# A change to a kernel

A Trainium2 kernel in raw Bass. Each change is traced through the code before it is run; then its result is given, and at the end why.

## The inputs

From the reference program:

~~~python
D_MODEL = 1024
BATCH = 1
SEQ = 256
DEPTH = 1
CHUNK = 64
PLE_DIM = 256
EPS = 1e-6
D_SGU = 1024
SGU_BLOCK = 128
SGU_HEADS = 8
SGU_HEAD_DIM = D_SGU // SGU_HEADS
D_CONV = 1024
CONV_WIDTH = 31
D_POOL = 1024
POOL_WINDOWS = (2, 4, 8, 16)
POOL_GROUPS = len(POOL_WINDOWS)
POOL_GROUP_DIM = D_POOL // POOL_GROUPS
N_BRANCH = 3
D_IN = 2 * D_SGU + 2 * D_CONV + D_POOL + N_BRANCH * D_MODEL
SPLITS = (2 * D_SGU, 2 * D_SGU + 2 * D_CONV, 2 * D_SGU + 2 * D_CONV + D_POOL)
D_FF = -(-8 * D_MODEL // (3 * 256)) * 256
HEAD_DIM = 64
N_HEADS_DIL = 8
N_HEADS_SB = 8
D_DIL = N_HEADS_DIL * HEAD_DIM
D_SB = N_HEADS_SB * HEAD_DIM
D_MIX = D_DIL + D_SB
DILATION_PATTERNS = ((128, 1), (512, 4), (2048, 16))
SB_BLOCK = 128
N_GROUPS = 4
EXPERTS_PER_GROUP = 8
N_EXPERTS = N_GROUPS * EXPERTS_PER_GROUP
TOP_K = 2
D_FF_EXPERT = D_MODEL // 2
MOE_BLOCK = 128
NORM_EPS = 1e-6
_drawn_inputs = setup_inputs
def setup_inputs(seed=0):
    out = dict(first_inputs(seed))
    for name, value in second_inputs(seed + 1).items():
        if name != "x":
            out[name + "_2"] = value
    return out
def setup_inputs(seed=0):
    import zlib
    import numpy as np
    out = dict(_drawn_inputs(seed))
    spreads = {}
    factors = {'g_sgu_v': 3.193,
     'b_sgu_v': 8.0,
     'b_dw': 3.369,
     'b_conv_ln': 6.66,
     'b_ada_2': 3.798,
     'g_mix_2': 8.0,
     'g_dil_out_2': 8.0,
     'g_sb_out_2': 8.0,
     'g_ffn_2': 8.0,
     'g_final_2': 2.873}
    for name, (base, spread) in spreads.items():
        noise = np.random.default_rng([zlib.crc32(name.encode()), seed]).standard_normal(out[name].shape)
        drawn = base * np.exp(spread * noise) if base else spread * noise
        out[name] = __import__('jax').numpy.asarray(drawn.astype(out[name].dtype))
    for name, factor in factors.items():
        out[name] = (out[name] * factor).astype(out[name].dtype)
    return out
~~~

## The kernel

This version passes the check below. Parts that the changes do not touch are left out, as marked.

~~~python
from contextlib import ExitStack
import numpy as np
import concourse.bass as bass
from concourse import mybir
F32 = mybir.dt.float32
F32R = mybir.dt.float32r
ALU = mybir.AluOpType
ACTF = mybir.ActivationFunctionType
AX = mybir.AxisListType.X
T = 256
D = 1024
NFF = 22
NE = 32
EPS = 1e-6
WIN = (2, 4, 8, 16)
# ... lines 16 to 18 left out
def constants():
    p = np.arange(128)
    at, parts, n = {}, [], 0
    def put(name, a):
        nonlocal n
        a = np.asarray(a, np.float32).reshape(128, -1)
        at[name] = (n, a.shape[1])
        parts.append(a)
        n += a.shape[1]
# ... lines 28 to 40 left out
    put("invc", np.tile(np.stack([1.0 / np.minimum(np.arange(1, 17), w) for w in WIN]).reshape(1, -1), (128, 1)))
# ... lines 42 to 44 left out
    put("iota", np.tile(np.arange(32)[None], (128, 1)))
    return np.concatenate(parts, 1), at
class Tok:
    def __init__(self, sem, val):
        self.sem, self.val = sem, val
def flat(waits):
    for w in waits:
# ... lines 52 to 55 left out
class Queue:
    def __init__(self, sem, chained):
        self.sem, self.chained, self.n, self.items, self.last = sem, chained, 0, [], None
    def op(self, fn, *waits):
        if self.chained and self.last:
            waits = (*waits, self.last)
        self.n += 1
        self.last = Tok(self.sem, self.n)
        self.items.append((fn, waits, (self.sem, 1)))
        return self.last
    def quiet(self, fn, *waits):
        self.items.append((fn, waits, None))
    def dma(self, dst, src, sem, *waits):
        self.items.append((lambda e: e.dma_start(dst, src), waits, (sem, 16)))
    def wait(self, *waits):
        self.items.append((None, waits, None))
    def emit(self, eng):
        seen = {}
        for fn, waits, inc in self.items:
            need = {}
            for w in flat(waits):
# ... lines 77 to 87 left out
def program(nc, I, out, const_at):
    with ExitStack() as ctx:
# ... lines 90 to 93 left out
        PE, ACT, DVE, POOL, SP = (Queue(sem("s_" + n), n in ("act", "dve", "pool"))
                                  for n in ("pe", "act", "dve", "pool", "sp"))
        sems = {}
        def dsem(name):
            if name not in sems:
                sems[name] = [sem("d_" + name), 0]
            sems[name][1] += 16
            return sems[name][0]
        def dtok(name):
            return Tok(*sems[name])
        ps = [ctx.enter_context(nc.psum_tensor(f"ps{i}", [128, 512], F32)) for i in range(8)]
        ps_free = [[] for _ in range(8)]
        ps_next = [0]
        ps_held = set()
        def bank():
            i = ps_next[0]
            while i in ps_held:
                i = (i + 1) % 8
            ps_next[0] = (i + 1) % 8
            return i
        base = (nc.sbuf_base + 31) // 32 * 32
        def at(name, off, n, dt=F32, parts=128):
            assert base + 4 * (off + n) <= nc.sbuf_usable_end, (name, off, n)
            return nc.alloc_sbuf_tensor_at(name, [parts, n], dt, offset=base + 4 * off)[:, :]
        def cols(w, a, n):
            return w[:, a:a + n].rearrange("(k p) n -> p k n", p=128)
        def k8(t):
            return t.rearrange("p (k n) -> p k n", k=8)
        O_X, O_RAW, O_SPL, O_XA, O_XB, O_AR = 3456, 5504, 15744, 23936, 28032, 32128
        TOP = 53208
        cst_w = const_at["iota"][0] + const_at["iota"][1]
        CST = at("cst", 0, 2056)
        def c_(name):
            o, n = const_at[name]
            return CST[:, o:o + n]
        ident, ones, mean = c_("ident"), c_("ones"), c_("mean")
        X = at("X", O_X, 2048).rearrange("p (t n) -> p t n", t=2)
# ... lines 131 to 133 left out
        SPH = [at(f"sph{i}", O_SPL + 4096 * i, 2048, F32R) for i in range(2)]
        SPLO = [at(f"spl{i}", O_SPL + 4096 * i + 2048, 2048, F32R) for i in range(2)]
        XAH, XAL = (k8(at(n, O_XA + 2048 * i, 2048, F32R)) for i, n in enumerate(("xah", "xal")))
        XBH, XBL = (k8(at(n, O_XB + 2048 * i, 2048, F32R)) for i, n in enumerate(("xbh", "xbl")))
        XA, XB = (XAH, XAL), (XBH, XBL)
        sm_at = [0]
        def small(n):
            a = sm_at[0]
            sm_at[0] += n
            assert sm_at[0] <= 640
            return SM[:, a:a + n]
        names = [0]
        def ar(off, n, k=None):
            names[0] += 1
            v = at(f"ar{names[0]}", O_AR + off, n)
# ... lines 149 to 232 stand in the diff
        for name, n in (("g_mix_pre", 8), ("b_dw", 8), ("g_conv_ln", 8), ("b_conv_ln", 8), ("s_pool", 8),
                        ("g_ffn_pre", 8), ("c_2", 8), ("g_mix_2", 8), ("g_dil_out_2", 4), ("g_sb_out_2", 4)):
            row_at[name] = r
            ACT.dma(rows[r:r + n, 0:128], I[name][0].rearrange("(a b) -> a b", b=128), dsem("rows"))
            r += n
        NR = r
        wdw = I["w_dw"][0].rearrange("k o (c p) -> (k o c) p", p=128)
        for j in range(2):
            ACT.dma(rows[0:124, 128 + 128 * j:256 + 128 * j], wdw[124 * j:124 * j + 124, :], dsem("rows"))
        def col(name, k):
            a = row_at[name] + k
            return COL[:, a:a + 1]
        def tap(k, c):
# ... lines 246 to 261 stand in the diff
            for tt in range(2):
                w = waits[0][tt] if isinstance(waits[0], list) else waits[0]
                t = ACT.op(lambda e, tt=tt: e.activation(tmp, X[:, tt, :], ACTF.Square, accum_out=ss[:, tt:tt + 1]),
                           w, *waits[1:])
            t = rstd(ss, 1.0 / D, t)
# ... lines 267 to 272 stand in the diff
                b = bank()
                for k in range(k0, k0 + 2):
                    for tt in range(2):
                        o = (k - k0) * 256 + tt * 128
                        t = PE.op(lambda e, b=b, o=o, s=src(tt, k): e.transpose(ps[b][:, o:o + 128], s, ident),
                                  *waits, *ps_free[b])
                if not isinstance(dst, tuple):
                    v = ps[b][:, :].rearrange("p (k n) -> p k n", k=2)
                    if (k0 // 2) % 2:
                        c = DVE.op(lambda e, k0=k0, v=v: e.tensor_copy(dst[:, k0:k0 + 2, :], v), t)
                    else:
                        c = ACT.op(lambda e, k0=k0, v=v: e.activation(dst[:, k0:k0 + 2, :], v, ACTF.Copy), t)
# ... lines 285 to 340 stand in the diff
                    ps[b][:, 0:n], x, w, start=(k == 0), stop=(k == nk - 1)), *waits, *ps_free[b])
# ... lines 342 to 376 stand in the diff
        CVO = ar(8432, 2048, 8)
        U = ar(10480, 2048, 8)
        V = ar(12528, 2048, 2)
        ZP = ar(14576, 8 * 272, 8)
        ZC = ar(16752, 8 * 272, 8)
        TMP = ar(18928, 1024)
        TMP2 = ar(19952, 1024)
        ZB = ar(6144, 8 * 272, 8)
# ... lines 385 to 392 stand in the diff
        ACT.dma(BV, I["b_sgu_v"][0].partition_broadcast(128), dsem("gv"))
        mz = POOL.op(lambda e: e.memset(CV[:, :, 0:30], 0.0))
        mz2 = POOL.op(lambda e: e.memset(ZP[:, :, 0:16], 0.0))
        taps = []
        def conv(n):
            for _ in range(min(n, len(taps))):
                taps.pop(0)()
        def glu_unit(c):
            def glu(b, t):
# ... lines 402 to 409 left out
                for k in range(1, 31):
                    taps.append(lambda k=k: DVE.op(lambda e: e.scalar_tensor_tensor(
                        out=CVO[:, c, :], in0=CV[:, c, k:k + 256], scalar=tap(k, c), in1=CVO[:, c, :],
                        op0=ALU.mult, op1=ALU.add)))
                return [m, s]
            return glu
        glu_free = [None, None]
# ... lines 417 to 429 stand in the diff
            fm_unit(XA, [], lambda b, t, n=n: [ACT.op(lambda e: e.activation(
                U[:, 2 * n:2 * n + 2, :], pair(b), ACTF.Gelu_apprx_tanh), t)])
            conv(10)
        t_u = ACT.last
        st, mv = small(24), small(4)
        for tt in range(2):
# ... lines 436 to 439 left out
        for tt in range(2):
# ... lines 441 to 443 left out
        for tt in range(2):
# ... lines 445 to 501 left out
        ps_free[bm] = [t_cc]
        SQ = ar(12528, 2048, 8)
        t_sq = ACT.op(lambda e: e.activation(SQ, CVO, ACTF.Square), t_cc, t_mix)
        def branch(src, br, waits, between=None):
            for n in range(4):
# ... lines 507 to 517 left out
                t = fm_unit(src, waits, ev)
# ... lines 519 to 523 left out
        def variance():
# ... lines 525 to 532 left out
            for c in range(8):
                a = ACT.op(lambda e, c=c: e.activation(CVO[:, c, :], CVO[:, c, :], ACTF.Silu,
                                                       bias=col("b_conv_ln", c), scale=col("g_conv_ln", c)), t)
# ... lines 536 to 553 left out
        t_pm = []
# ... lines 555 to 566 left out
        u.freed.append(t)
        t_brc = branch(XA, 2, t_pm)
        for n in range(4):
            t_cs[n] = split_operand(CVO[:, 2 * n:2 * n + 2, :], XB, 2 * n, 2, t_cs[n], t_bra)
        branch(XB, 1, t_cs)
        GR = ar(10480, 1024)
# ... lines 573 to 588 stand in the diff
        t_az = POOL.op(lambda e: e.memset(ADA, 0.0), t_end1)
        ACT.dma(ADA[0:1, :], I["b_ada_2"], dsem("ada"), t_az)
        def ada(m):
            u = take()
            for k in range(8):
                a = DVE.op(lambda e, u=u, k=k, m=m: e.scalar_tensor_tensor(
                    out=ADA[:, 256 * m:256 * m + 256], in0=k8(u.raw)[:, k, :], scalar=cond[:, k:k + 1],
# ... lines 596 to 669 stand in the diff
            t = PE.op(lambda e, j=j, b=b: e.matmul(ps[b][:, j:j + 1], ADA[:, 128 * j:128 * j + 128], ones[:, 0:1],
                                                   start=True, stop=True), t_ada, *ps_free[b])
        t_mcp = t
        t = DVE.op(lambda e, b=b: e.tensor_copy(MC, ps[b][:, 0:16]), t)
        ps_free[b] = [t]
        t_mc = DVE.op(lambda e: e.scalar_tensor_tensor(out=MC[:, 8:16], in0=MC[:, 8:16], scalar=1.0,
                                                       in1=COL[:, row_at["g_mix_2"]:row_at["g_mix_2"] + 8],
                                                       op0=ALU.add, op1=ALU.mult))
        MR = ADA[:, 2048:6144].rearrange("p (k n) -> p k n", k=4)
        QK = [ar(6144 + 1024 * n, 1024, 4) for n in range(4)]
# ... lines 680 to 702 stand in the diff
            t = PE.op(lambda e, b=b, v=v: e.matmul(ps[b][:, :], ones, v, start=True, stop=True), *ps_free[b], t_ada)
            a = ACT.op(lambda e, b=b, v=v: e.activation(v, ps[b][:, :], ACTF.Copy), t)
            ps_free[b] = [a]
        t_mr = a
        t_in = [DVE.last, ACT.last, PE.last]
        t_qk = {}
        def qk(kind, n):
            dst = QK[("qd", "kd", "qs", "ks").index(kind)]
            fm_unit(XB, hts, lambda b, t: [ACT.op(lambda e: e.activation(
                dst[:, 2 * n:2 * n + 2, :], pair(b), ACTF.Copy), t, t_in)])
# ... lines 713 to 723 stand in the diff
        before, upto = c_("before"), c_("upto")
        S = {}
        def sb_scores(g):
            LA, LB = L4[2 * g], L4[2 * g + 1]
            for h in range(4 * g, 4 * g + 4):
                b = bank()
# ... lines 730 to 766 left out
        def values(P, V_, g, waits):
            b0, b1 = bank(), bank()
            for h in range(4):
                hh, o = (4 * g + h) * 64, h * 64
                PE.quiet(lambda e, h=h, o=o, hh=hh: e.matmul(ps[b0][:, o:o + 64], P[:, h, 0:128],
                                                             V_[:, 0, hh:hh + 64], start=True, stop=True),
                         *waits, *ps_free[b0])
# ... lines 774 to 787 left out
        def di_scores(g):
# ... lines 789 to 804 left out
            for h in range(4):
                for tt, o, n in ((0, 0, 128), (1, 128, 256)):
                    a = ACT.op(lambda e, h=h, tt=tt, o=o, n=n: e.activation(
                        LC[:, h, o:o + n], LC[:, h, o:o + n], ACTF.Exp, bias=mx3[:, tt, hg + h:hg + h + 1],
                        scale=0.125), t)
# ... lines 810 to 850 left out
        di_turn(1)
        di_values(1)
        ss = small(4)
        for n, O in enumerate((OD, OS)):
            for tt in range(2):
                t = ACT.op(lambda e, n=n, O=O, tt=tt: e.activation(TMPA[:, 0:512], O[:, tt, :], ACTF.Square,
# ... lines 857 to 869 stand in the diff
        TMPX = at("tmp4", O_XB, 1024)
        TMPY = at("tmp5", O_XB + 1024, 512)
        t_x4 = []
        for j in range(4):
            tt, nn = j // 2, j % 2
            a = DVE.op(lambda e, b=banks[j], nn=nn: e.tensor_tensor(TMPY, ps[b][:, :],
# ... lines 876 to 884 left out
        ACT.dma(GF2, I["g_ffn_2"][0].partition_broadcast(128), dsem("gf2"), t_at, t_atd)
        ACT.dma(GFI, I["g_final_2"].partition_broadcast(128), dsem("gfi"), t_at, t_atd)
        WR = ar(0, 8 * 36, 8)
        ACT.dma(WR[:, :, 0:4], I["w_group_2"][0].rearrange("(k p) n -> p k n", p=128), dsem("wr"), t_ot)
        ACT.dma(WR[:, :, 4:36], I["w_expert_2"][0].rearrange("(k p) n -> p k n", p=128), dsem("wr"), t_ot)
        H2 = at("h2", O_SPL + 6144, 2048).rearrange("p (t n) -> p t n", t=2)
        HT = k8(at("ht", O_XA, 2048))
# ... lines 892 to 898 left out
        def stream(*pieces):
# ... lines 900 to 902 left out
            for view, src in pieces:
                SP.dma(view(SLOT[i]), src, slot_sem[i], slot_free[i])
# ... lines 905 to 909 left out
        for tt in range(2):
            DVE.op(lambda e, tt=tt: e.tensor_tensor(H2[:, tt, :], H2[:, tt, :], GF2, ALU.mult), *th)
            t = DVE.op(lambda e, tt=tt: e.tensor_tensor(H2[:, tt, :], H2[:, tt, :], MR[:, 1, :], ALU.add))
        hts = to_T(lambda tt, k: H2[:, tt, k * 128:k * 128 + 128], HT, 8, None, t)
        RT = at("RT", 3016, 72).rearrange("p (t n) -> p t n", t=2)
        for tt in range(2):
# ... lines 916 to 942 left out
        hot1, hot2, tmp = (small(64).rearrange("p (t g) -> p t g", t=2) for _ in range(3))
# ... lines 944 to 962 left out
        before, ones = c_("before"), c_("ones")
        PE.quiet(lambda e, b=b: e.matmul(ps[b][:, 0:32], before, AS[:, 0, :], start=True, stop=True), t_as,
                 *ps_free[b])
        PE.quiet(lambda e, b=b: e.matmul(ps[b][:, 32:64], ones, AS[:, 0, :], start=True, stop=False))
# ... lines 967 to 970 left out
        ps_free[b] = [t]
# ... lines 972 to 978 left out
        ps_free[b] = [t]
# ... lines 980 to 997 left out
        def gather(g):
# ... lines 999 to 1010 left out
            done = []
# ... lines 1012 to 1051 left out
        def turn(x):
# ... lines 1053 to 1060 left out
            for tt in range(2):
                v = SW[n][:, tt * 512 + (x % 4) * 128:tt * 512 + (x % 4) * 128 + 128]
                t2 = PE.op(lambda e, b=b, v=v, tt=tt: e.transpose(ps[b][:, 128 + 128 * tt:256 + 128 * tt], v, ident),
# ... lines 1064 to 1073 left out
        def down(x):
# ... lines 1075 to 1077 left out
            bb = [bank(), bank()]
# ... lines 1079 to 1128 left out
        for tt in range(2):
# ... lines 1130 to 1132 left out
        for tt in range(2):
            tg = DVE.op(lambda e, tt=tt: e.tensor_tensor(H2[:, tt, :], H2[:, tt, :], GFI, ALU.mult), dtok("gfi"), *t)
        SP.dma(out[0].rearrange("(t p) d -> p t d", p=128), H2, dsem("out"), tg)
        SP.wait(dtok("out"))
        emit_all()
def general(nc, ctx, I, flag, HT, Y, WL, ring, ps, room):
    TMP, HH = room
    names = ("gpe", "gact", "gdve", "dg", "du", "dd")
    s_pe, s_act, s_dve, s_g, s_u, s_d = sems = [ctx.enter_context(nc.semaphore(n)) for n in names]
    G, U = (ring[n].rearrange("p (k n) -> p k n", k=8) for n in (0, 1))
    W = ring[2].rearrange("p (k n) -> p k n", k=4)
    with nc.If(flag > 0):
        with nc.Fori(0, NE) as x:
            with nc.Block() as block:
                @block.sync
                def _(eng):
# ... lines 1149 to 1152 left out
                def _(eng):
# ... lines 1154 to 1169 left out
                def _(eng):
                    for f in range(4):
                        eng.wait_ge(s_pe, f + 1)
                        eng.activation(TMP[:, f * 256:f * 256 + 256], ps[f][:, 0:256], ACTF.Silu).then_inc(s_act, 1)
                @block.vector
                def _(eng):
# ... lines 1176 to 1179 left out
                    for j in range(4):
                        y = Y[:, j // 2, (j % 2) * 512:(j % 2) * 512 + 512]
                        eng.wait_ge(s_pe, 5 + j)
                        eng.scalar_tensor_tensor(out=y, in0=ps[4 + j][:, :], scalar=WL[:, j // 2, bass.ds(x, 1)],
                                                 in1=y, op0=ALU.mult, op1=ALU.add).then_inc(s_dve, 1)
# ... lines 1185 to 1192 left out
def kernel(**inputs):
# ... lines 1194 to 1196 left out
    arrays, I = {}, {}
    for name in _INS:
        a = np.ascontiguousarray(inputs[name])
        arrays[f"in_{name}"] = a
        I[name] = nc.dram_tensor(f"in_{name}", a.shape, mybir.dt.from_np(a.dtype), kind="ExternalInput").ap()
    cst, at = constants()
    arrays["in_cst"] = cst
    I["cst"] = nc.dram_tensor("in_cst", cst.shape, F32, kind="ExternalInput").ap()
# ... lines 1205 to 1208 left out
~~~

## The check

Each version is built for the chip and then run in the instruction-level simulator with its race detector on. The run must end, and the outputs must be finite and agree with the reference within bounds. A version can fail by a data race, a semaphore race, a deadlock, NaN or inf, wrong values, a read of memory that it has not written, or a refusal by the build. The simulator fills memory that was never written with NaN and refuses most reads of bytes that still belong to an earlier tile.

## Change 1, to the kernel above

~~~diff
--- before.py
+++ after.py
@@ -149,84 +149,94 @@
             return v if k is None else v.rearrange("p (k n) -> p k n", k=k)
         raw_sem = [sem(f"d_raw{i}") for i in range(NRAW)]
         raw_n = [0] * NRAW
-        units, loaded, split_at, took, n_split = [], [0], [0], [0], [0]
-        spl_free = [[], []]
-        lo_engines = []
+        units, took, n_split = [], [0], [0]
+        spl_free, spl_half = [[[], []], [[], []]], [None, None]
         class Unit:
-            def __init__(self, pieces, split, lo):
-                self.pieces, self.split, self.lo, self.freed = pieces, split, lo, []
-        def plan(pieces, split=True, lo="pool"):
-            units.append(Unit(pieces, split, lo))
-        def load_all():
-            for v, u in enumerate(units):
+            def __init__(self, pieces, half, lo):
+                self.pieces, self.half, self.lo, self.freed = pieces, half, lo, []
+        def by_columns(r, h):
+            return k8(r)[:, :, 128 * h:128 * h + 128]
+        def by_rows(r, h):
+            return r[:, 1024 * h:1024 * h + 1024]
+        def plan(pieces, half=by_columns, lo="pool"):
+            units.append(Unit(pieces, half, lo))
+        def load_all(a, b):
+            for v in range(a, b):
+                u = units[v]
                 i = v % NRAW
                 for view, src in u.pieces:
                     SP.dma(view(RAW[i]), src, raw_sem[i], units[v - NRAW].freed if v >= NRAW else None)
                     raw_n[i] += 16
                 u.raw, u.tok = RAW[i], Tok(raw_sem[i], raw_n[i])
         def do_split(u):
-            if not u.split or hasattr(u, "hi"):
+            if not u.half or hasattr(u, "hi"):
                 return
             i = n_split[0] % 2
             n_split[0] += 1
-            u.i = i
-            u.hi, u.lo_ = SPH[i], SPLO[i]
-            w = u.width
-            a = ACT.op(lambda e: e.activation(u.hi[:, 0:w], u.raw[:, 0:w], ACTF.Copy), u.tok, spl_free[i])
+            u.i, u.hi, u.lo_, u.ready = i, SPH[i], SPLO[i], []
             q = POOL if u.lo == "pool" else DVE
-            u.ready = q.op(lambda e: e.tensor_tensor(u.lo_[:, 0:w], u.raw[:, 0:w], u.hi[:, 0:w], ALU.subtract), a)
-            u.freed.append(u.ready)
+            for h in range(2):
+                H, L, R = u.half(u.hi, h), u.half(u.lo_, h), u.half(u.raw, h)
+                free = spl_free[i][h] if spl_half[i] is u.half else [*spl_free[i]]
+                a = ACT.op(lambda e, H=H, R=R: e.activation(H, R, ACTF.Copy), u.tok, free)
+                u.ready.append(q.op(lambda e, H=H, R=R, L=L: e.tensor_tensor(L, R, H, ALU.subtract), a))
+            spl_half[i] = u.half
+            u.freed.append(u.ready[1])
         def take():
             v = took[0]
             took[0] += 1
             do_split(units[v])
-            for n in range(v + 1, min(v + 3, len(units))):
-                if units[n].split:
+            for n in range(v + 1, min(v + 4, len(units))):
+                if units[n].half:
                     do_split(units[n])
                     break
             return units[v]
-        def done(u, tok):
-            spl_free[u.i] = [tok]
-        def whole(w, a):
-            plan([(k8, cols(w, a, 256))])
+        def done(u, h, tok):
+            spl_free[u.i][h] = [tok]
+        def whole(w, a, half=by_columns):
+            plan([(k8, cols(w, a, 256))], half)
         def halves(w, a, b):
             plan([(lambda r: k8(r)[:, :, 0:128], cols(w, a, 128)), (lambda r: k8(r)[:, :, 128:256], cols(w, b, 128))])
         w_in, w_ff, w_ada, w2 = I["w_in"][0], I["w_ffn_in"][0], I["w_ada_2"][0], I["w_in_2"][0]
         for c in range(8):
             halves(w_in, 2048 + 128 * c, 3072 + 128 * c)
-        for a in [1024 + 256 * n for n in range(4)] + [256 * n for n in range(4)] + [4096 + 256 * n for n in range(4)]:
+        for n in range(4):
+            whole(w_in, 1024 + 256 * n, by_rows)
+        for a in [256 * n for n in range(4)] + [4096 + 256 * n for n in range(4)]:
             whole(w_in, a)
         for n in range(12):
             whole(w_in, 5120 + 256 * n)
         for n in range(4):
             whole(I["w_sgu_out"][0], 256 * n)
         plan([(lambda r: r.rearrange("p (g k n) -> p g k n", g=4, k=2),
-               I["w_pool"][0].rearrange("g (k p) n -> p g k n", p=128))], split=False)
-        for name in ("w_pool_out", "w_conv_out", "w_out"):
+               I["w_pool"][0].rearrange("g (k p) n -> p g k n", p=128))], None)
+        for name, half in (("w_pool_out", by_columns), ("w_conv_out", by_columns), ("w_out", by_rows)):
             for n in range(4):
-                whole(I[name][0], 256 * n)
+                whole(I[name][0], 256 * n, half)
+        n_ada = 0
         for c in range(NFF):
             halves(w_ff, 128 * c, 2816 + 128 * c)
-            if c < 20 or True:
-                plan([(k8, cols(w_ada, 256 * c, 256))], split=False)
-        for c in range(NFF, 24):
-            plan([(k8, cols(w_ada, 256 * c, 256))], split=False)
+            for _ in range(2 if c in (6, 13) else 1):
+                plan([(k8, cols(w_ada, 256 * n_ada, 256))], None)
+                n_ada += 1
         for c in range(11):
             plan([(lambda r: r.rearrange("p (k n) -> p k n", k=2),
-                   I["w_ffn_out"][0][256 * c:256 * c + 256, :].rearrange("(k p) n -> p k n", p=128))])
-        plan([(lambda r: r.rearrange("p (k n) -> p k n", k=2), I["w_ple"][0].rearrange("(k p) n -> p k n", p=128))])
+                   I["w_ffn_out"][0][256 * c:256 * c + 256, :].rearrange("(k p) n -> p k n", p=128))], by_rows,
+                 "pool" if c % 2 else "dve")
+        plan([(lambda r: r.rearrange("p (k n) -> p k n", k=2), I["w_ple"][0].rearrange("(k p) n -> p k n", p=128))],
+             by_rows)
         for n in range(4):
-            whole(I["w_ple_gate"][0], 256 * n)
-        for a in (1536, 2048, 2560, 0, 512, 1024):
-            whole(w2, a)
-            whole(w2, a + 256)
+            whole(I["w_ple_gate"][0], 256 * n, by_rows)
+        for a, half in ((1536, by_columns), (2048, by_columns), (2560, by_rows),
+                        (0, by_columns), (512, by_columns), (1024, by_rows)):
+            whole(w2, a, half)
+            whole(w2, a + 256, half)
         for n in range(4):
-            whole(I["w_out_2"][0], 256 * n)
-        for v, u in enumerate(units):
-            u.width = 2048
-            u.lo = "dve" if v > 20 and v % 2 else "pool"
-        SP.dma(X, I["x"][0].rearrange("(t p) d -> p t d", p=128), dsem("x"))
-        SP.dma(CST[:, 0:cst_w], I["cst"], dsem("cst"))
+            whole(I["w_out_2"][0], 256 * n, by_rows)
+        SP.dma(CST[:, 0:128], I["cst"][:, 0:128], dsem("idn"))
+        SP.dma(CST[:, cst_w - 64:cst_w], I["cst"][:, cst_w - 64:cst_w], dsem("idn"))
+        for tt in range(2):
+            SP.dma(X[:, tt, :], I["x"][0, tt * 128:tt * 128 + 128, :], dsem("x"))
         rows = ar(10472, 384)
         row_at = {}
         r = 0
@@ -246,16 +256,20 @@
             a = NR + k * 8 + c
             return COL[:, a:a + 1]
         bank()
-        cst, rws = dtok("cst"), dtok("rows")
+        idn, rws = dtok("idn"), dtok("rows")
+        load_all(0, 2)
         SP.wait(rws)
-        load_all()
-        PE.quiet(lambda e: e.transpose(ps[0][:, 0:NR], rows[0:NR, 0:128], ident[0:NR, 0:NR]), cst, rws)
+        load_all(2, 5)
+        SP.dma(CST[:, 128:cst_w - 64], I["cst"][:, 128:cst_w - 64], dsem("cst"))
+        cst = dtok("cst")
+        load_all(5, len(units))
+        PE.quiet(lambda e: e.transpose(ps[0][:, 0:NR], rows[0:NR, 0:128], ident[0:NR, 0:NR]), idn, rws)
         PE.quiet(lambda e: e.transpose(ps[0][:, NR:NR + 124], rows[0:124, 128:256], ident[0:124, 0:124]))
         t = PE.op(lambda e: e.transpose(ps[0][:, NR + 124:NR + 248], rows[0:124, 256:384], ident[0:124, 0:124]))
         t_col = DVE.op(lambda e: e.tensor_copy(COL[:, 0:NR + 248], ps[0][:, 0:NR + 248]), t)
         ps_free[0] = [t_col]
         def rstd(ss, scale, *waits):
-            t = ACT.op(lambda e: e.activation(ss, ss, ACTF.Sqrt, bias=c_("eps"), scale=scale), cst, *waits)
+            t = ACT.op(lambda e: e.activation(ss, ss, ACTF.Sqrt, bias=c_("eps"), scale=scale), idn, *waits)
             return DVE.op(lambda e: e.reciprocal(ss, ss), t)
         def norm_scaled(dst, tmp, *waits):
             ss = small(2)
@@ -267,6 +281,40 @@
             a = ACT.op(lambda e: e.activation(dst[:, 1, :], X[:, 1, :], ACTF.Copy, scale=ss[:, 1:2]), t)
             t = DVE.op(lambda e: e.tensor_scalar(dst[:, 0, :], X[:, 0, :], ss[:, 0:1], None, ALU.mult), *waits[1:])
             return [a, t]
+        def scale_of(ss, scale, dg, *waits):
+            t = rstd(ss, scale, *waits)
+            return DVE.op(lambda e: e.tensor_scalar(dg, ident, ss, None, ALU.mult), t)
+        def norm_T(dg, tmp, dst, evac, xw, free, put=None):
+            ss = small(2)
+            banks = [bank() for _ in range(4)]
+            for tt in range(2):
+                t = ACT.op(lambda e, tt=tt: e.activation(tmp[:, 0:1024], X[:, tt, :], ACTF.Square,
+                                                         accum_out=ss[:, tt:tt + 1]), xw[tt], free)
+                t = scale_of(ss[:, tt:tt + 1], 1.0 / D, dg[:, 128 * tt:128 * tt + 128], t)
+                for k in range(8):
+                    o = (k % 2) * 256 + tt * 128
+                    p = PE.op(lambda e, b=banks[k // 2], o=o, k=k, tt=tt: e.matmul(
+                        ps[b][:, o:o + 128], X[:, tt, k * 128:k * 128 + 128], dg[:, 128 * tt:128 * tt + 128],
+                        start=True, stop=True), t, *ps_free[banks[k // 2]])
+            return [put(banks[n], 2 * n, p) if put else out_T(banks[n], dst, 2 * n, evac, p) for n in range(4)]
+        def out_T(b, dst, k0, evac, t):
+            hi, lo = dst
+            vs = [(k, ps[b][:, (k - k0) * 256:(k - k0) * 256 + 256], evac(k) if evac else None)
+                  for k in range(k0, k0 + 2)]
+            for k, v, s in vs:
+                if s is None:
+                    a = ACT.op(lambda e, h=hi[:, k, :], v=v: e.activation(h, v, ACTF.Copy), t)
+                else:
+                    a = ACT.op(lambda e, h=hi[:, k, :], v=v, s=s: e.activation(h, v, ACTF.Copy, scale=s), t, t_col)
+            for k, v, s in vs:
+                h, l = hi[:, k, :], lo[:, k, :]
+                if s is None:
+                    d = DVE.op(lambda e, h=h, l=l, v=v: e.tensor_tensor(l, v, h, ALU.subtract), a)
+                else:
+                    d = DVE.op(lambda e, h=h, l=l, v=v, s=s: e.scalar_tensor_tensor(
+                        out=l, in0=v, scalar=s, in1=h, op0=ALU.mult, op1=ALU.subtract), a)
+            ps_free[b] = [d]
+            return d
         def to_T(src, dst, nk, evac, *waits):
             toks = []
             for k0 in range(0, nk, 2):
@@ -285,56 +333,61 @@
                     ps_free[b] = [c]
                     toks.append(c)
                     continue
-                hi, lo = dst
-                vs = [(k, ps[b][:, (k - k0) * 256:(k - k0) * 256 + 256], evac(k) if evac else None)
-                      for k in range(k0, k0 + 2)]
-                for k, v, s in vs:
-                    if s is None:
-                        a = ACT.op(lambda e, h=hi[:, k, :], v=v: e.activation(h, v, ACTF.Copy), t)
-                    else:
-                        a = ACT.op(lambda e, h=hi[:, k, :], v=v, s=s: e.activation(h, v, ACTF.Copy, scale=s), t)
-                for k, v, s in vs:
-                    h, l = hi[:, k, :], lo[:, k, :]
-                    if s is None:
-                        d = DVE.op(lambda e, h=h, l=l, v=v: e.tensor_tensor(l, v, h, ALU.subtract), a)
-                    else:
-                        d = DVE.op(lambda e, h=h, l=l, v=v, s=s: e.scalar_tensor_tensor(
-                            out=l, in0=v, scalar=s, in1=h, op0=ALU.mult, op1=ALU.subtract), a)
-                ps_free[b] = [d]
-                toks.append(d)
+                toks.append(out_T(b, dst, k0, evac, t))
             return toks
         def split_operand(src, dst, k0, n, wait, *free):
             hi, lo = dst
             a = ACT.op(lambda e: e.activation(hi[:, k0:k0 + n, :], src, ACTF.Copy), wait, *free)
             return DVE.op(lambda e: e.tensor_tensor(lo[:, k0:k0 + n, :], src, hi[:, k0:k0 + n, :], ALU.subtract), a)
-        def products(out_ap, pairs, waits, start=True, stop=True):
+        def products(out_ap, pairs, waits, start=True, stop=True, each=None):
             n = len(pairs)
             for i, ((sh, sl), (mh, ml)) in enumerate(pairs):
                 first, last = start and i == 0, stop and i == n - 1
-                PE.quiet(lambda e, a=sh, b=mh, f=first: e.matmul(out_ap, a, b, start=f, stop=False), *waits)
+                PE.quiet(lambda e, a=sh, b=mh, f=first: e.matmul(out_ap, a, b, start=f, stop=False), *waits,
+                         each[i] if each else None)
                 PE.quiet(lambda e, a=sh, b=ml: e.matmul(out_ap, a, b, start=False, stop=False))
                 t = PE.op(lambda e, a=sl, b=mh, l=last: e.matmul(out_ap, a, b, start=False, stop=l))
             return t
-        def fm_unit(xT, waits, on_bank, nk=8):
+        def fm_unit(xT, xw, on_bank):
             u = take()
             H, L = k8(u.hi), k8(u.lo_)
             b = bank()
             for h in range(2):
                 t = products(ps[b][:, h * 256:h * 256 + 256],
                              [((H[:, k, h * 128:h * 128 + 128], L[:, k, h * 128:h * 128 + 128]),
-                               (xT[0][:, k, :], xT[1][:, k, :])) for k in range(nk)],
-                             [u.ready, *waits, *ps_free[b]])
-            done(u, t)
+                               (xT[0][:, k, :], xT[1][:, k, :])) for k in range(8)],
+                             [u.ready[h], *ps_free[b]], each=[xw[k // 2] for k in range(8)] if xw else None)
+                done(u, h, t)
             ps_free[b] = on_bank(b, t)
             return t
-        def tm_unit(xT, waits, outs, u=None, nk=8):
+        def tm_unit(xT, xw, outs, waits):
+            u = take()
             H, L = k8(u.hi), k8(u.lo_)
-            for tt in range(2):
-                c = slice(tt * 128, tt * 128 + 128)
-                t = products(outs[tt], [((xT[0][:, k, c], xT[1][:, k, c]), (H[:, k, :], L[:, k, :]))
-                                        for k in range(nk)], [u.ready, *waits])
-            done(u, t)
-            return t
+            ts = []
+            for h in range(2):
+                ks = range(4 * h, 4 * h + 4)
+                for tt in range(2):
+                    c = slice(tt * 128, tt * 128 + 128)
+                    t = products(outs[tt], [((xT[0][:, k, c], xT[1][:, k, c]), (H[:, k, :], L[:, k, :]))
+                                            for k in ks], [u.ready[h], *waits], h == 0, h == 1,
+                                 [xw[k // 2] for k in ks] if xw else None)
+                    ts.append(t)
+                done(u, h, t)
+            return ts[2:]
+        def tm_pair(xT, xw):
+            bb = [bank(), bank()]
+            return bb, tm_unit(xT, xw, [ps[b][:, 0:256] for b in bb], [*ps_free[bb[0]], *ps_free[bb[1]]])
+        def wide(xT, outs, waits, first, last):
+            u = take()
+            H, L = (v.rearrange("p (k n) -> p k n", k=2) for v in (u.hi, u.lo_))
+            ts = [None] * 4
+            for k in range(2):
+                for j in range(4):
+                    cc, cn = slice((j // 2) * 128, (j // 2) * 128 + 128), slice((j % 2) * 512, (j % 2) * 512 + 512)
+                    ts[j] = products(ps[outs[j]][:, :], [((xT[0][:, k, cc], xT[1][:, k, cc]), (H[:, k, cn], L[:, k, cn]))],
+                                     [u.ready[k], waits, *ps_free[outs[j]]], first and k == 0, last and k == 1)
+                done(u, k, ts[3])
+            return ts
         def plain(xT, W, nk, tt, b, n, *waits):
             for k in range(nk):
                 t = PE.op(lambda e, x=xT[:, k, tt * 128:tt * 128 + 128], w=W[:, k, :], k=k: e.matmul(
@@ -342,35 +395,33 @@
             return t
         def pair(b):
             return ps[b][:, :].rearrange("p (k n) -> p k n", k=2)
-        def token_major(xT, waits):
+        def token_major(xT, xw):
             banks, toks = [bank() for _ in range(4)], [None] * 4
             for n in range(4):
-                u = take()
                 nn, h = n // 2, n % 2
                 outs = [ps[banks[tt * 2 + nn]][:, h * 256:h * 256 + 256] for tt in range(2)]
-                t = tm_unit(xT, [*waits, *ps_free[banks[nn]], *ps_free[banks[2 + nn]]], outs, u)
-                toks[nn] = toks[2 + nn] = t
+                toks[nn], toks[2 + nn] = tm_unit(xT, xw, outs, [*ps_free[banks[nn]], *ps_free[banks[2 + nn]]])
             return banks, toks
         def post_norm(banks, toks, grow, gtok, tmp):
             ss4, ss = small(4), small(2)
-            for j in range(4):
-                t = ACT.op(lambda e, j=j: e.activation(tmp[:, 0:512], ps[banks[j]][:, :], ACTF.Square,
-                                                       accum_out=ss4[:, j:j + 1]), toks[j], DVE.last)
-            v = ss4.rearrange("p (t n) -> p t n", n=2)
-            t = DVE.op(lambda e: e.tensor_tensor(ss, v[:, :, 0], v[:, :, 1], ALU.add), t)
-            t = rstd(ss, 1.0 / D, t)
-            out_ = []
-            for j in range(4):
-                tt, nn = j // 2, j % 2
-                a = DVE.op(lambda e, j=j, tt=tt, nn=nn: e.scalar_tensor_tensor(
-                    out=tmp[:, 512:1024], in0=ps[banks[j]][:, :], scalar=ss[:, tt:tt + 1],
-                    in1=grow[:, nn * 512:nn * 512 + 512], op0=ALU.mult, op1=ALU.mult), gtok)
-                ps_free[banks[j]] = [a]
-                t = DVE.op(lambda e, tt=tt, nn=nn: e.tensor_tensor(
-                    X[:, tt, nn * 512:nn * 512 + 512], X[:, tt, nn * 512:nn * 512 + 512],
-                    tmp[:, 512:1024], ALU.add))
-                if nn:
-                    out_.append(t)
+            out_, free = [], DVE.last
+            for tt in range(2):
+                for j in (2 * tt, 2 * tt + 1):
+                    t = ACT.op(lambda e, j=j: e.activation(tmp[:, 0:512], ps[banks[j]][:, :], ACTF.Square,
+                                                           accum_out=ss4[:, j:j + 1]), toks[j], free)
+                s1 = ss[:, tt:tt + 1]
+                t = DVE.op(lambda e, tt=tt, s1=s1: e.tensor_tensor(s1, ss4[:, 2 * tt:2 * tt + 1],
+                                                                   ss4[:, 2 * tt + 1:2 * tt + 2], ALU.add), t)
+                t = rstd(s1, 1.0 / D, t)
+                for nn in range(2):
+                    j, c = 2 * tt + nn, slice(nn * 512, nn * 512 + 512)
+                    a = DVE.op(lambda e, j=j, s1=s1, c=c: e.scalar_tensor_tensor(
+                        out=tmp[:, 512:1024], in0=ps[banks[j]][:, :], scalar=s1, in1=grow[:, c],
+                        op0=ALU.mult, op1=ALU.mult), gtok, t)
+                    ps_free[banks[j]] = [a]
+                    t = DVE.op(lambda e, tt=tt, c=c: e.tensor_tensor(X[:, tt, c], X[:, tt, c], tmp[:, 512:1024],
+                                                                     ALU.add))
+                out_.append(t)
             return out_
         G = ar(0, 6144, 24)
         CV = ar(6144, 8 * 286, 8)
@@ -385,8 +436,7 @@
         GV, BV = ar(16752, 1024), ar(17776, 1024)
         WS, WST = ar(0, 1024), ar(1024, 1024)
         BSR = ar(2048, 1024)
-        t = norm_scaled(V, TMP, dtok("x"), t_col)
-        hts = to_T(lambda tt, k: V[:, tt, k * 128:k * 128 + 128], XA, 8, lambda k: col("g_mix_pre", k), *t)
+        hts = norm_T(V[:, 0, :], TMP, XA, lambda k: col("g_mix_pre", k), [dtok("x")] * 2, None)
         ACT.dma(WS.rearrange("p (h j) -> p h j", h=8), I["w_sgu_s"][0].rearrange("h i j -> i h j"), dsem("ws"))
         ACT.dma(BSR[0:1, :], I["b_sgu_s"].rearrange("a h i -> a (h i)"), dsem("ws"))
         ACT.dma(GV, I["g_sgu_v"][0].partition_broadcast(128), dsem("gv"))
@@ -417,13 +467,13 @@
         for c in range(8):
             fm_unit(XA, hts, glu_unit(c))
             conv(11)
+        for q in (PE, DVE, ACT, POOL):
+            q.wait(cst)
         for n in range(4):
-            b = bank()
-            u = take()
-            t = tm_unit(XA, ps_free[b], [ps[b][:, 0:256], ps[b][:, 256:512]], u)
-            a = ACT.op(lambda e, n=n, b=b: e.activation(V[:, :, n * 256:n * 256 + 256], pair(b),
-                                                        ACTF.Gelu_apprx_tanh), t)
-            ps_free[b] = [a]
+            bb, ts = tm_pair(XA, hts)
+            for tt in range(2):
+                ps_free[bb[tt]] = [ACT.op(lambda e, n=n, b=bb[tt], tt=tt: e.activation(
+                    V[:, tt, n * 256:n * 256 + 256], ps[b][:, 0:256], ACTF.Gelu_apprx_tanh), ts[tt])]
             conv(10)
         t_v = ACT.last
         for n in range(4):
@@ -573,16 +623,13 @@
         ACT.dma(GR, I["g_mix_post"][0].partition_broadcast(128), dsem("gmp"), t_bra)
         banks, toks = token_major(XA, merged)
         t_x1 = post_norm(banks, toks, GR, dtok("gmp"), TMP)
-        XS = V
-        t = norm_scaled(XS, TMP2, t_x1, t_pm[3])
-        hts = to_T(lambda tt, k: XS[:, tt, k * 128:k * 128 + 128], XB, 8, lambda k: col("g_ffn_pre", k), *t)
+        hts = norm_T(V[:, 0, :], TMP2, XB, lambda k: col("g_ffn_pre", k), t_x1, t_pm[3])
         t_end1 = [PE.last, DVE.last, ACT.last]
         ADA = ar(0, 6144)
-        FF = ar(6144, NFF * 256, NFF)
-        GR2 = ar(11776, 1024)
-        FS = [tuple(at(f"fs{n}{p}", O_AR + 12800 + 1024 * n + 512 * p, 512, F32R).rearrange("p (k n) -> p k n", k=2)
-                    for p in range(2)) for n in range(2)]
-        TMPF = ar(14848, 1024)
+        GR2 = ar(17408, 1024)
+        FF = [at(f"ff{p}", O_AR + 6144 + 5632 * p, NFF * 256, F32R).rearrange("p (k n) -> p k n", k=NFF)
+              for p in range(2)]
+        TMPF = ar(18432, 1024)
         ACT.dma(GR2, I["g_ffn_post"][0].partition_broadcast(128), dsem("gfp"), t_end1)
         cond = small(8)
         t_c = ACT.op(lambda e: e.activation(cond, COL[:, row_at["c_2"]:row_at["c_2"] + 8], ACTF.Silu))
@@ -596,74 +643,54 @@
                     in1=ADA[:, 256 * m:256 * m + 256], op0=ALU.mult, op1=ALU.add), u.tok, t_c, dtok("ada"))
             u.freed.append(a)
             return a
-        sil = [None, None]
+        sil, t_ff = [None, None], []
+        n_ada = 0
         for c in range(NFF):
             def ffg(b, t, c=c):
                 h = (c % 2) * 512
                 s = ACT.op(lambda e: e.activation(TMPF[:, h:h + 256], ps[b][:, 0:256], ACTF.Silu), t, sil[c % 2],
                            t_end1)
-                m = DVE.op(lambda e: e.tensor_tensor(FF[:, c, :], ps[b][:, 256:512], TMPF[:, h:h + 256],
-                                                     ALU.mult), s)
-                sil[c % 2] = m
+                m = DVE.op(lambda e: e.tensor_tensor(TMPF[:, h + 256:h + 512], ps[b][:, 256:512],
+                                                     TMPF[:, h:h + 256], ALU.mult), s)
+                a = ACT.op(lambda e: e.activation(FF[0][:, c, :], TMPF[:, h + 256:h + 512], ACTF.Copy), m)
+                sil[c % 2] = DVE.op(lambda e: e.tensor_tensor(FF[1][:, c, :], TMPF[:, h + 256:h + 512],
+                                                              FF[0][:, c, :], ALU.subtract), a)
+                t_ff.append(sil[c % 2])
                 return [m, s]
             fm_unit(XB, hts, ffg)
-            ada(c)
-        ada(22)
-        t_ada = ada(23)
-        fs_free = [None, None]
+            for _ in range(2 if c in (6, 13) else 1):
+                t_ada = ada(n_ada)
+                n_ada += 1
         banks = [bank() for _ in range(4)]
-        fs_tok = {}
-        def split_ff(c):
-            fs_tok[c] = split_operand(FF[:, 2 * c:2 * c + 2, :], FS[c % 2], 0, 2, sil[1], fs_free[c % 2])
-        split_ff(0)
         for c in range(11):
-            if c < 10:
-                split_ff(c + 1)
-            u = take()
-            H, L = (v.rearrange("p (k n) -> p k n", k=2) for v in (u.hi, u.lo_))
-            fh, fl = FS[c % 2]
-            for j in range(4):
-                tt, nn = j // 2, j % 2
-                cc, cn = slice(tt * 128, tt * 128 + 128), slice(nn * 512, nn * 512 + 512)
-                toks[j] = products(ps[banks[j]][:, :], [((fh[:, k, cc], fl[:, k, cc]), (H[:, k, cn], L[:, k, cn]))
-                                                        for k in range(2)],
-                                   [u.ready, fs_tok[c], *ps_free[banks[j]]], c == 0, c == 10)
-            done(u, PE.last)
-            fs_free[c % 2] = PE.last
+            toks = wide([f[:, 2 * c:2 * c + 2, :] for f in FF], banks, t_ff[2 * c + 1], c == 0, c == 10)
         t_x2 = post_norm(banks, toks, GR2, dtok("gfp"), TMPF)
-        PR = ar(15872, 512, 2)
+        PR = ar(19456, 512, 2)
+        PT = tuple(at(f"pt{p}", O_AR + 19968 + 512 * p, 512, F32R).rearrange("p (k n) -> p k n", k=2)
+                   for p in range(2))
         ACT.dma(PR, I["p"][0, 0].rearrange("(t p) d -> p t d", p=128), dsem("p"), t_end1)
-        t_ffd = PE.last
-        pts = to_T(lambda tt, k: PR[:, tt, k * 128:k * 128 + 128], FS[0], 2, None, dtok("p"), t_ffd)
+        pts = to_T(lambda tt, k: PR[:, tt, k * 128:k * 128 + 128], PT, 2, None, dtok("p"), t_end1)
         h2 = to_T(lambda tt, k: X[:, tt, k * 128:k * 128 + 128], XA, 8, None, *t_x2)
-        u = take()
-        H, L = (v.rearrange("p (k n) -> p k n", k=2) for v in (u.hi, u.lo_))
         b2 = [bank() for _ in range(4)]
-        for j in range(4):
-            tt, nn = j // 2, j % 2
-            cc, cn = slice(tt * 128, tt * 128 + 128), slice(nn * 512, nn * 512 + 512)
-            t2 = products(ps[b2[j]][:, :], [((FS[0][0][:, k, cc], FS[0][1][:, k, cc]), (H[:, k, cn], L[:, k, cn]))
-                                            for k in range(2)], [u.ready, *pts, *ps_free[b2[j]]])
-        done(u, t2)
+        ps_held.update(b2)
+        t2 = wide(PT, b2, pts, True, True)[3]
         t_x3 = []
         for n in range(4):
-            u = take()
-            b = bank()
-            t = tm_unit(XA, [*h2, *ps_free[b]], [ps[b][:, 0:256], ps[b][:, 256:512]], u)
+            bb, ts = tm_pair(XA, h2)
             h = (n % 2) * 512
-            a = ACT.op(lambda e, b=b, h=h: e.activation(TMPF[:, h:h + 512], ps[b][:, :], ACTF.Sigmoid), t,
-                       t_x3[n - 2] if n > 1 else t_x2[1])
-            ps_free[b] = [a]
             for tt in range(2):
-                bb = b2[tt * 2 + n // 2]
-                v = TMPF[:, h + tt * 256:h + tt * 256 + 256]
-                a = DVE.op(lambda e, v=v, bb=bb, n=n: e.tensor_tensor(
-                    v, v, ps[bb][:, (n % 2) * 256:(n % 2) * 256 + 256], ALU.mult), a, t2)
-                ps_free[bb] = [a]
+                v, b, w = TMPF[:, h + tt * 256:h + tt * 256 + 256], bb[tt], b2[tt * 2 + n // 2]
+                a = ACT.op(lambda e, b=b, v=v: e.activation(v, ps[b][:, 0:256], ACTF.Sigmoid), ts[tt],
+                           t_x3[n - 2] if n > 1 else t_x2[1])
+                ps_free[b] = [a]
+                a = DVE.op(lambda e, v=v, w=w, n=n: e.tensor_tensor(
+                    v, v, ps[w][:, (n % 2) * 256:(n % 2) * 256 + 256], ALU.mult), a, t2)
+                ps_free[w] = [a]
                 t = DVE.op(lambda e, v=v, tt=tt, n=n: e.tensor_tensor(
                     X[:, tt, n * 256:n * 256 + 256], X[:, tt, n * 256:n * 256 + 256], v, ALU.add))
             t_x3.append(t)
         t_x3 = t_x3[3]
+        ps_held.clear()
         MC = small(16)
         b = bank()
         for j in range(16):
@@ -680,23 +707,16 @@
         VV = [ar(10240 + 1024 * n, 1024, 2) for n in range(2)]
         TMPA = ar(12288, 1024)
         L4 = [ar(13312 + 1536 * n, 1536, 4) for n in range(4)]
-        XS = ar(13312, 2048, 2)
+        DG = ar(13312, 256)
         HF = ar(15360, 2048, 8)
         OD, OS = ar(0, 1024, 2), ar(1024, 1024, 2)
-        t = norm_scaled(XS, TMPA, t_x3, PE.last, DVE.last)
-        hts = []
-        for k0 in range(0, 8, 2):
-            b = bank()
-            for k in range(k0, k0 + 2):
-                for tt in range(2):
-                    o = (k - k0) * 256 + tt * 128
-                    p = PE.op(lambda e, b=b, o=o, s=XS[:, tt, k * 128:k * 128 + 128]: e.transpose(
-                        ps[b][:, o:o + 128], s, ident), *t, *ps_free[b])
+        def modulated(b, k0, p):
             for k in range(k0, k0 + 2):
                 a = DVE.op(lambda e, k=k, v=ps[b][:, (k - k0) * 256:(k - k0) * 256 + 256]: e.tensor_scalar(
                     HF[:, k, :], v, MC[:, 8 + k:9 + k], MC[:, k:k + 1], ALU.mult, ALU.add), p)
             ps_free[b] = [a]
-            hts.append(split_operand(HF[:, k0:k0 + 2, :], XB, k0, 2, a))
+            return split_operand(HF[:, k0:k0 + 2, :], XB, k0, 2, a)
+        hts = norm_T(DG, TMPA, None, None, [t_x3] * 2, [PE.last, DVE.last], modulated)
         for j in range(8):
             b = bank()
             v = ADA[:, 2048 + 512 * j:2560 + 512 * j]
@@ -713,11 +733,10 @@
             t_qk[kind, n] = ACT.last
         def vv(kind, n):
             dst = VV[("vd", "vs").index(kind)]
-            b = bank()
-            u = take()
-            t = tm_unit(XB, [*hts, *ps_free[b]], [ps[b][:, 0:256], ps[b][:, 256:512]], u)
-            ps_free[b] = [ACT.op(lambda e: e.activation(dst[:, :, 256 * n:256 * n + 256], pair(b), ACTF.Copy), t,
-                                 t_in)]
+            bb, ts = tm_pair(XB, hts)
+            for tt in range(2):
+                ps_free[bb[tt]] = [ACT.op(lambda e, b=bb[tt], tt=tt: e.activation(
+                    dst[:, tt, 256 * n:256 * n + 256], ps[b][:, 0:256], ACTF.Copy), ts[tt], t_in)]
             t_qk[kind, n] = ACT.last
         def head(n, h):
             return QK[n][64 * (h % 2):64 * (h % 2) + 64, h // 2, :]
@@ -857,13 +876,20 @@
                                                                    accum_out=ss[:, 2 * n + tt:2 * n + tt + 1]),
                            DVE.last)
         t = rstd(ss, 1.0 / 512, t)
-        for n, O in enumerate((OD, OS)):
-            for tt in range(2):
-                t = DVE.op(lambda e, n=n, O=O, tt=tt: e.tensor_scalar(O[:, tt, :], O[:, tt, :],
-                                                                      ss[:, 2 * n + tt:2 * n + tt + 1], None, ALU.mult))
-        t_at, t_atd = PE.last, DVE.last
-        mts = to_T(lambda tt, k: (OD if k < 4 else OS)[:, tt, (k % 4) * 128:(k % 4) * 128 + 128], XA, 8,
-                   lambda k: col("g_dil_out_2", k) if k < 4 else col("g_sb_out_2", k - 4), t)
+        DGA = ar(8192, 512, 4)
+        t = DVE.op(lambda e: e.tensor_tensor(DGA, ident.unsqueeze(1).broadcast_to((128, 4, 128)),
+                                             ss.unsqueeze(2).broadcast_to((128, 4, 128)), ALU.mult), t)
+        t_at, t_atd = PE.last, t
+        mts = []
+        for k0 in range(0, 8, 2):
+            b = bank()
+            for k in range(k0, k0 + 2):
+                for tt in range(2):
+                    o = (k - k0) * 256 + tt * 128
+                    p = PE.op(lambda e, b=b, o=o, s=(OD if k < 4 else OS)[:, tt, (k % 4) * 128:(k % 4) * 128 + 128],
+                              d=DGA[:, 2 * (k // 4) + tt, :]: e.matmul(ps[b][:, o:o + 128], s, d, start=True,
+                                                                       stop=True), t, *ps_free[b])
+            mts.append(out_T(b, XA, k0, lambda k: col("g_dil_out_2", k) if k < 4 else col("g_sb_out_2", k - 4), p))
         t_ot = PE.last
         banks, toks = token_major(XA, mts)
         t_w2o = PE.last
~~~

### Trace

1. The hunks, in order.
   - Unit/plan/load_all/do_split: each split becomes two halves with its own `ready`; `spl_free[i][h]` replaces one list; take looks ahead to v+3.
   - Plan list: `by_rows` units; ada units get two extra slots at c = 6 and 13.
   - Constant load: columns 0:128 and the last 64 under `idn`, the middle under `cst`, issued after raw loads 0..4.
   - `norm_T`, `out_T`: transpose by matmul with diag(rstd), in four banks.
   - products/fm_unit/tm_unit/tm_pair/wide: waits per k and per half.
   - post_norm per token tile; FF as a hi/lo pair; PT; GR2, TMPF and PR moved; `ps_held` around b2.
   - Attention: norm_T with `modulated`; DGA at 8192.

2. Raw slots. `load_all(0,2)`, `(2,5)`, `(5,len)` run before any take, so `units[v-NRAW].freed` is passed as a list object and filled later; `flat` evaluates it at emit. As before, slots free through `freed`. `u.freed.append(u.ready[1])` covers half 0: POOL and DVE are built chained, each op waiting on the previous token, so ready[1] implies ready[0], and each implies its ACT copy. Closed.

3. Does the SP order deadlock? SP: idn, X, then raw 0..1, `SP.wait(rws)`, raw 2..4, cst, raw 5 on. Rows come on ACT DMAs without a wait on SP. If NRAW is 5 (raw region 5504..15744 is 10240 = 5x2048), loads 0..4 need no freed token; load 5 needs unit 0's split, which of the raw loads needs only raw 0. The `cst` DMA precedes that. It cannot be stuck behind a freed wait. Closed.

4. Semaphore `idn`: two DMAs, 32 total; `idn = dtok("idn")` is taken after both, and waits are for 32. `x`: two DMAs, dtok 32, used as `[dtok("x")] * 2`. `rows`: 12 in all, waited in full. Only full totals are met. `cst` is 16. No sem is shared with a partial wait.

5. Who sees the constants? `ident` is 0:128 if put first; `eps` and `iota` must lie within the last 64. iota is 32 wide and last; line 42-44's puts are left out, but rstd waits idn deliberately. PE's first transpose waits idn, and norm_T's `ident` read by DVE comes after rstd, which waits idn on ACT. Consumers of middle constants (`ones`, `mean`, `invc`) come after `for q in (PE, DVE, ACT, POOL): q.wait(cst)`. Before that, between the glu units, any `c_` reads are in left-out lines 402-409: glu uses ps, TMP, CV and taps from COL. The POOL ops there are memsets. Nothing printed reads the middle early.

6. Half views. For unit i buffers, `spl_free[i][h] if spl_half[i] is u.half else [*spl_free[i]]`: the latter is a list of lists, flattened (flat is recursive, its body partly left out; lists nested previously, e.g. `t_in` list inside `op` waits, and `t, t_in`). Here `free` is list of lists passed as one wait: depth two. The old code passed `spl_free[i]`, depth one; `units[..].freed` depth one. In the old version `norm_scaled(V, TMP, ...)` passed `hts` splatted. Later `t_pm[3]`, and the `ADA` memset waits the `t_end1` list. Whether flat recurses lies in lines 52-55: four lines, `for w in waits:` then presumably a list test and a `yield from flat(w)`. The passing code already shows `norm_scaled(..., t_x1, t_pm[3])` with a list taken apart. The four lines (52-55) fit recursion; the printed lines do not settle it.

7. Does done run before the next do_split that reuses slot i? take(v) may split v and one later unit. n_split alternates. With v in use on slot 0, the lookahead splits n on slot 1, whose previous user is the split unit before v. fm_unit calls take first, then done after its products; the previous unit's done has run. In `wide`, take then done per k. tm_unit likewise. The lookahead to v+3: the loop breaks at the first unit with `half`, even if it is already split (do_split returns at once), so at most one ahead. Case: ada units between. take(halves c=6): ahead n = ada, ada, then halves c=7 at v+3; split on the other slot, whose user c=5 is done. take(ada) finds halves 7 already split and breaks. From the second ada in the same way. Units: w_pool has half None; take of the pool unit uses raw only. Closed: two slots suffice.

8. Unit order. Ada count: 22 + 2 = 24, matching 24 slices of 256 = 6144; both plan and use loops use `2 if c in (6, 13)`. Raw slots: ada u.freed gets its last DVE token. Fine.

9. Half geometry. fm_unit consumes column half h with `u.ready[h]`: by_columns, matching 128h. tm_unit consumes k 4h..4h+3: by_rows, 1024h. wide consumes k = row half of 1024: fine. Which units go to which? glu halves: fm. 1024.. V: by_rows, tm_pair. 256n U and 4096: fm. w_out: token_major, by_rows. w_ple_gate: tm. w2 order 1536, 2048 fm, 2560 vs by_rows; 0, 512 fm; 1024 by_rows. w_out_2 by_rows. `do_split` default lo is "pool" now. All agree.

10. Does `products` set start flags correctly in shared banks? fm_unit: h=0 group 0:256 closes before h=1 starts: the start clears bits of the bank but group 0 is finished. tm_unit interleaves tt=0 and tt=1 across h, so two groups are open; tm_pair puts them in two banks, and token_major in banks[nn] and banks[2+nn]. Different banks. Wide: four separate banks. norm_T: each 128-column piece is a single start/stop matmul; no accumulation. The Trainium skill says a start clears bits, not data, so earlier pieces survive. Closed.

11. token_major waits `*ps_free[banks[nn]]` while n = 1 writes columns 256:512; ps_free unchanged until post_norm. Reading: post_norm for j=0 uses toks[0], overwritten by n=1's ts. For nn, last n wins. TensorE finishes matmuls in order. Good. In tm_unit, `ts[2:]` are the h=1 tokens for tt 0, 1. In `wide` ts at k=1 are used.

12. Bank allocation in norm_T: four banks fetched up front. `b2` held: tm_pair draws two of the four left; ps_next wraps and skips held. At b2, `banks` of FFN have been freed by post_norm; bank() does not check but PE waits ps_free. pts and h2 are to_T banks, freed by d. wide waits ps_free[outs[j]], a fresh list. bm: elsewhere held banks (lines 445-501) are hidden; `ps_held.clear()` at t_x3 would drop a hold still live, but none is printed and later code rotates itself. norm_T's `*ps_free[...]` inside the loop is unchanged until evac. In `modulated`, the `a` closure binding of dst is immediate by default args. Fine.

13. tmp buffers. norm_T Square into tmp for tt=0 then tt=1 on ACT, chained. First norm: dg = V[:,0,:]'s first 256 columns, tmp TMP, fresh. V is overwritten by Gelu later, ACT after fm units whose PE tokens follow norm_T's matmuls. Second: dg = V[:,0,:], `free` = t_pm[3], tmp TMP2; V region overlaps SQ (12528). dg write on DVE: its wait is t after rstd, after ACT square with xw and free. SQ readers: variance's matmuls on PE, whose results ACT/DVE consumed before; t_x1 depends on PE products through w_out, later in PE order than everything, and merged. Covered by in-order PE.

14. Third: DG at 13312, TMPA at 12288, free = PE.last, DVE.last. ACT waits these. FF spans 6144..17408: HF at 15360 and DG overlap FF, whose last reader is PE wide, before PE.last. QK at 6144 written after. TMPF 18432..19456, PR 19456..19968, PT 19968..20992; the arena ends at 53208-32128 = 21080. Fits. GR2 17408..18432. L4 ends 13312+6144 = 19456, overlapping TMPF/GR2, guarded by t_x3/DVE.last chain. PR and PT writes wait t_end1; TMP2 19952..20976 overlaps PR's tail and PT: TMP2's last writer is norm_T's Square, ACT, within t_end1's ACT.last. GR (10480) inside FF: FF[0] writes follow `s` with t_end1; FF is written after. ZC, GV earlier. TMPF first write waits t_end1. GR2 DMA waits t_end1.

15. ADA 0..6144 memset waits t_end1. Fine. G there was read before.

16. post_norm: tmp[:,0:512] squares with `free` = DVE.last at entry; tt=1's Square writes 0:512 while DVE uses 512:1024. No clash. For the FFN, TMPF's last DVE readers precede DVE.last at entry. `toks[j]` given. The w_out TMP: same.
    t_x2 as list of two: `t_x2[1]` used. In the ple loop, h = (n%2)*512: v at h+tt*256 waits t_x3[n-2]; earlier post_norm DVE reads are before t_x2[1]. Good.

17. ffg: TMPF h..h+512; `sil[c%2]` is the later DVE subtract, so slot reuse is safe. Returns [m, s], bank readers. FF F32R operands are written by ACT and DVE into F32R tiles, so rounded. wide waits t_ff[2c+1], DVE chained, implying ACT.

18. norm_T's matmul takes fp32 X and fp32 dg: as full fp32 operands; stop/start per piece. PE waits t after DVE dg; also X from xw via ACT's chain. lhsT = X slice [tokens, 128 feats], rhs diag: out[f, t] = X[t,f]*rstd[t]. Correct.

19. DGA at ar(8192,512): region 8192..8704 is QK[2] (qs), last read by sb_scores on PE. The writer is DVE waiting t = rstd, whose Square waits DVE.last, an OD/OS evacuation downstream of values on PE after all scores. Operands: `ident.unsqueeze(1).broadcast_to` and `ss.unsqueeze(2)`, both SBUF at partition 0. ss index 2n+tt; DGA[:, 2*(k//4)+tt]. Matches. `t_at` = PE.last and `t_atd` = t guard GF2/GFI, whose locations are hidden. Formerly `t_atd` was the last scaling. OD and OS are now read by PE matmuls after t_at; WR at 0 waits t_ot, set after mts. GF2's place (lines 876-884) is not printed; if it lay on OD, the old code's transposes would also have come after t_at. DGA is new there, though: a GF2 placed on 8192..8704 would wait only t_at and t_atd, and DGA's matmuls come later. The printed lines do not show its address.

20. Weighing. The riskiest new access is DGA at 8192 against later DMA into that area, with the half-split waits second; the latter closes on `free = spl_free[i][h] if spl_half[i] is u.half`. No printed line yields a failure. The forecast is a pass, with doubt on GF2/GFI and the early constants.

Verdict before the run: it passes the check (chance of passing: 71 in 100).

### Result

The version passed the check.

## Why change 1 passed

A near version failed with a data race:

~~~text
RaceCondition: Single-core race (core 0)
WRITE(sph0_58) without proper synchronization with prior op READ(sph0_58) which is Pool instruction #105, but this WRITE is only synchronized with Pool instructions through #104.
Prior Instruction I-885 :  PL TensorTensor wait:S[s_pool]>=99 out=[dt.float32r@spl0_60_set+1024:[[2048, 128], [1, 1024]]] in=[dt.float32@raw2_55_set+1024:[[2048, 128], [1, 1024]], dt.float32r@sph0_58_set+1024:[[2048, 128], [1, 1024]]] op=AluOpType.subtract  update:S[s_pool]++1
[cut]
~~~

From that version to this one:

~~~diff
--- before.py
+++ after.py
@@ -151,5 +151,5 @@
         raw_n = [0] * NRAW
         units, took, n_split = [], [0], [0]
-        spl_free = [[[], []], [[], []]]
+        spl_free, spl_half = [[[], []], [[], []]], [None, None]
         class Unit:
             def __init__(self, pieces, half, lo):
@@ -178,6 +178,8 @@
             for h in range(2):
                 H, L, R = u.half(u.hi, h), u.half(u.lo_, h), u.half(u.raw, h)
-                a = ACT.op(lambda e, H=H, R=R: e.activation(H, R, ACTF.Copy), u.tok, spl_free[i][h])
+                free = spl_free[i][h] if spl_half[i] is u.half else [*spl_free[i]]
+                a = ACT.op(lambda e, H=H, R=R: e.activation(H, R, ACTF.Copy), u.tok, free)
                 u.ready.append(q.op(lambda e, H=H, R=R, L=L: e.tensor_tensor(L, R, H, ALU.subtract), a))
+            spl_half[i] = u.half
             u.freed.append(u.ready[1])
         def take():
@@ -671,4 +673,5 @@
         h2 = to_T(lambda tt, k: X[:, tt, k * 128:k * 128 + 128], XA, 8, None, *t_x2)
         b2 = [bank() for _ in range(4)]
+        ps_held.update(b2)
         t2 = wide(PT, b2, pts, True, True)[3]
         t_x3 = []
@@ -688,4 +691,5 @@
             t_x3.append(t)
         t_x3 = t_x3[3]
+        ps_held.clear()
         MC = small(16)
         b = bank()
~~~

The easiest break is the half-by-half freeing of the two split slots. `by_columns` half 0 takes columns 0:128 of every k block, while `by_rows` half 0 takes the first 1024 columns. When a slot passes from one form to the other, the new half 0 crosses both old halves, so the token of old half 0 alone does not cover it.

The near version waited on `spl_free[i][h]` only. Its message shows Pool #105 reading `sph0_58_set+1024:[[2048, 128], [1, 1024]]`, which is `by_rows` half 1, while the new write is ordered only through #104, the half 0 subtract. The message does not print the writing instruction. Likely it is the ACT copy of a `by_columns` unit: the third `w_out` unit followed in that slot by the first `w_ff` unit fits slot 0 and `raw2`, with five raw slots.

The passing version takes `[*spl_free[i]]` when `spl_half[i] is u.half` fails. The half 1 PE token follows products that waited on `u.ready[1]`, and so on #105. The rule comes from the code and the message.

`ps_held.update(b2)` closes another risk: otherwise `tm_pair` at n = 2 would draw `b2[0]` and `b2[1]`, and `b2[1]` is still to be read. That omission alone was not run.

On a chip. No chip run of this version is shown, and a pass in the simulator leaves that open.

The trace in hindsight. The forecast was right. Step 6 quoted the deciding line, but asked only whether `flat` takes the nested list, not why a change of half form needs both tokens; step 20 closed the risk on that line without the overlap. Step 12 covered the bank hold.

These three statements are false. The first is in step 5: "The POOL ops there are memsets". With `lo` at "pool", Pool also runs the split subtracts there; they read no constants. In step 6, the old `norm_scaled(V, TMP, dtok("x"), t_col)` did not pass `hts`; `hts` was assigned afterwards, from the `to_T` call that took `*t`. In step 9, `do_split` has no default `lo`: the default is that of `plan`, it was "pool" before as well, and what the change removed is the loop that overwrote `u.lo`.

The pass settles the nested list, the early constants and the GF2/GFI placement for the simulator. Steps 5, 6, 13 and 19 leaned on left-out lines: the constant order and glu body, `flat`, the variance reads, and the score and evacuation code. Step 9's "All agree" did not examine the consumers of `w_sgu_out`, `w_pool_out` or `w_conv_out`.

To carry over. When a change frees a reused buffer in parts, check each handover where the next user cuts it differently: a new part must wait for every old part whose bytes it overlaps.
